# Transformer block: Fourier and mLSTM mixing, then product-key expert lookup

A Trainium2 kernel in raw Bass, and a series of changes to it. Each change is traced through the code, then its result is given.

The kernel runs one block on 256 tokens of width 2048: modulation, an input projection, an mLSTM mixer of eight heads beside a four-group Fourier mixer, an output projection with residual, and a retrieval stage that gathers rows of two expert tables. PE, ACT, DVE, Pool and SP each run their own program, and named semaphores order them. PE writes eight PSUM banks that are reused phase by phase. ACT and DVE copy them out and raise counts such as `fn1_free`, `num_free` and `yT_ready` that PE waits for before it refills a bank. Large buffers such as `H`, `qh` and `ring` are reused under several views, for example `yT` in the first 4096 columns of `H`.

## The inputs

The reference program's inputs, by name, type and shape:

~~~text
x: float32 [1, 256, 2048]
c: float32 [1, 2048]
ctx: float32 [1, 256, 2048]
c_ctx: float32 [2048]
w_mod: float32 [1, 2048, 12288]
b_mod: float32 [1, 12288]
g_norm_mix: float32 [1, 2048]
g_norm_ffn: float32 [1, 2048]
w_in: float32 [1, 2048, 4128]
b_gate: float32 [1, 32]
conv_qk: float32 [1, 3, 3, 1024]
g_fourier: float32 [1, 1024]
g_mlstm: float32 [1, 1024]
w_out: float32 [1, 2048, 2048]
w_query: float32 [1, 2048, 2048]
sub_keys: float32 [1, 8, 2, 128, 128]
expert_u: float32 [1, 16384, 2048]
expert_v: float32 [1, 16384, 2048]
g_final: float32 [2048]
~~~

## The kernel

This version passes the check below. Parts that the changes do not touch are left out, as marked.

~~~python
from contextlib import ExitStack
import numpy as np
import concourse.bass as bass
from concourse import mybir
from concourse.alu_op_type import AluOpType as ALU
F32 = mybir.dt.float32
U32 = mybir.dt.uint32
ACT = mybir.ActivationFunctionType
AX_X = mybir.AxisListType.X
P = 128
D = 2048
KB = D // P
T = 256
TB = T // P
GRID_W = 64
ROWS = T // GRID_W
CH = 512
KH = KB // 2
FW = D // 2
FG = 4
GW = FW // FG
MH = 8
DV = 128
DK = 64
EPS = 1e-6
PH = 8
NK = 128
TOPK = 16
FAR = -1e30
LOWEST = -3e38
HALF = T // 2 + 1
SINES = T // 2 - 1
SCORE_BANKS = ((0, 1), (2, 7))
FN_BANKS = ((5, 6), (0, 1))
ROW_SUM_BEHIND = [20, 31]
SPREAD_ORDER = (0, 1, 2, 3)
RANKS = TB * PH * TOPK
BLOCK_RANKS = PH * TOPK
EARLY_SLOTS = (4, 7, 8, 6) * 5
MIDDLE_SLOTS = (2, 3, 0, 1, 4, 7, 8, 6)
LATE_SLOTS = (2, 3, 0, 1, 4, 6, 5)
FIRST_SLOTS = EARLY_SLOTS + 2 * MIDDLE_SLOTS
LEAD = 40
FIRST_V = 9
LAG = 4
U_SLOTS, V_SLOTS = 9, 7
CLOSING = 24
SOFT_FIRST = 3
SOFT_AT = {16: 3, 36: 4, 60: 5} | {g * TOPK + 3: g + 1 for g in range(5, TB * PH - 1)}
NORM_AT = {52: 3, 64: 4, 77: 5} | {g * TOPK + TOPK // 2: g + 1 for g in range(5, TB * PH - 1)}
Y_BLOCKS = [*range(KB // 2, KB), *range(KB // 2)]
Y_BANKS = (0, 1, 3, 4, 0, 1, 3, 4, 4, 5, 6, 3, 4, 5, 6, 3)
Y_BEFORE = (None, None, None, None, 0, 1, 2, 3, 7, None, None, 6, 8, 9, 10, 11)
HALVES = (1, 0)
KEY_BANKS = (0, 1, 4, 5)
H2T_BANKS = ((4, 5, 6, 7), (4, 5, 4, 5))
PICK_STEPS = 24
C_ID = 0
C_DFT = C_ID + P
C_MASK = C_DFT + 2 * CH
C_IOTA = C_MASK + 2 * P
C_ONE = C_IOTA + 16
C_EPS = C_ONE + 32
C_ZERO = C_EPS + 1
C_SEL = C_ZERO + P
C_GATE = C_SEL + 2
C_ALL = C_GATE + 104
V_C = 0
V_B = 32
V_G = 64
V_CONV = 80
V_ALL = V_CONV + 72
W_IN_CHUNKS = [3, 2, 4, 5, 6, 7, 0, 1]
GATE_ROWS = [0, 64, 32, 96]
NG = 104
MODB = 16
MODB_SCAN, MODB_LATE = 8, 12
QUARTERS, MODA_K = 4, KB // 4
MODA_BANKS = (0, 5)
X_BANK = 6
def u_slot(r):
    n = len(FIRST_SLOTS)
    return FIRST_SLOTS[r] if r < n else LATE_SLOTS[(r - n) % len(LATE_SLOTS)]
def lag_behind(u):
    return LAG if u < RANKS - CLOSING else LAG - (u - (RANKS - CLOSING)) // (CLOSING // LAG)
U_BEFORE = [max((p for p in range(r) if u_slot(p) == u_slot(r)), default=None) for r in range(RANKS)]
U_LOADS = [sum(u_slot(p) == u_slot(r) for p in range(r + 1)) for r in range(RANKS)]
def constants():
# ... lines 89 to 101 left out
    c[1::32, C_SEL + 1] = 1.0
    for g, r in enumerate(GATE_ROWS):
        for part in range(4):
            for h in range(MH):
                c[32 * part + g * MH + h, C_GATE + r + h] = 1.0
    return c
def build(nc, x, c, ctx, c_ctx, w_mod, b_mod, g_norm_mix, g_norm_ffn, w_in, b_gate, conv_qk,
          g_fourier, g_mlstm, w_out, w_query, sub_keys, expert_u, expert_v, g_final, consts, out):
    with ExitStack() as stack:
        def sb(name, shape, dt=F32):
            return stack.enter_context(nc.sbuf_tensor(name, shape, dt))
        def sem(name):
            return stack.enter_context(nc.semaphore(name))
        ps = stack.enter_context(nc.psum_tensor("ps", [P, 8, CH], F32))
        ring = sb("ring", [P, 8, D])
        A = sb("A", [P, TB, D])
        B = sb("B", [P, TB, D])
        H = sb("H", [P, KB, CH])
        KT = sb("KT", [P, 4, 2 * T])
        QT = sb("QT", [P, 4, T])
        VX = sb("VX", [P, 4, MH, DV + 1])
        modrow = sb("modrow", [P, D])
        gy = sb("gy", [P, D])
        K = sb("K", [P, C_ALL])
        wg = sb("wg", [P, KB, 4 * MH])
        acc = sb("acc", [P, 4, CH])
        qh = sb("qh", [P, 2, 4, T])
# ... lines 129 to 147 left out
        W = [ringf[:, i * KH * CH:(i + 1) * KH * CH].rearrange("p (k n) -> p k n", k=KH)
             for i in range(4)]
        WA = [ringf[:, i * KH * CH:(i + 1) * KH * CH].rearrange("p (k n) -> p k n", k=MODA_K)
# ... lines 151 to 154 left out
        WO = [halves_of(W[1]), halves_of(W[0]),
# ... lines 156 to 162 left out
        WE = [KT[:], *(t.rearrange("p (k n) -> p k n", k=4) for t in (
# ... lines 164 to 172 left out
        sines = qh[:].rearrange("p a b t -> p (a b t)")[:, 0:4 * SINES].rearrange(
            "p (r b n) -> p r b n", r=2, b=TB)
        yT = Hf[:, 0:4096].rearrange("p (k t) -> p k t", k=KB)
        ga1, sh2 = Hf[:, 4096:6144], Hf[:, 6144:8192]
        ga2 = KTf[:, 0:D]
        sc2 = qh[:].rearrange("p a b t -> p (a b t)")
        g2 = VXf[:, 0:D]
        h2T = yT
        keys_raw = gy[:].rearrange("p (h n) -> p h n", h=2 * PH)
        keysT = modrow[:].rearrange("p (h n) -> p h n", h=2 * PH)
# ... lines 183 to 198 left out
        neg_dram = nc.dram_tensor("neg_rows", (2, MH, T), F32, kind="Internal").ap()
        mod_dram = nc.dram_tensor("mod_rows", (4, D), F32, kind="Internal").ap()
        names = """ym_ready picked pick_step ld_id ld_const ld_we ld_c ld_rows ld_x ld_ctx ld_wg ld_bg ld_gy ld_bm
        ld_x2 ld_gffn st_mod ld_ga1 ld_sc2 ld_sh2 ld_ga2 ld_keys ld_gfin bg_zero silu_c vec_psum vec_ready vecz_zero vecz_ready moda_free
        modcol_psum mod_ready ssq std rstd xn_ready xT_psum ht_act ht_dve w_free m_free row_sum
# ... lines 204 to 209 left out
        S = {n: sem(n) for n in names}
# ... lines 211 to 218 left out
        def chain(engine, name):
            count = [0]
            def link(ins):
                count[0] += 1
                ins.then_inc(S[name], 1)
                engine.wait_ge(S[name], count[0])
            return link
        def dve_chain(engine):
            def steps(n):
                count = [0]
                def step(ins):
                    count[0] += 1
                    assert count[0] <= PICK_STEPS
                    ins.then_inc(S["pick_step"], 1)
                    engine.wait_ge(S["pick_step"], n * PICK_STEPS + count[0])
                return step
# ... lines 235 to 237 left out
        def _(sp):
            sp.dma_start(ident, consts[:, C_ID:C_ID + P]).then_inc(S["ld_id"], 16)
            def load(piece, src, kh, n0):
                sp.dma_start(W[piece % 2], src[kh * KH * P:(kh + 1) * KH * P, n0].rearrange(
                    "(k p) n -> p k n", p=P)).then_inc(w_ld[piece % 2], 16)
# ... lines 243 to 253 left out
            def load_early(q):
                c0 = W_IN_CHUNKS[0] * CH
                sp.dma_start(WE[q], wi[4 * q * P:4 * (q + 1) * P, c0:c0 + CH].rearrange(
                    "(k p) n -> p k n", p=P)).then_inc(S["ld_we"], 16)
# ... lines 258 to 275 left out
            for piece in range(8):
                n, kh = piece // 2, HALVES[piece % 2]
                if piece == 2:
                    sp.wait_ge(S["num_done"], 4 * MH)
                if piece >= 3:
                    sp.wait_ge(S["w_free"], 32 + piece - 2)
# ... lines 282 to 285 left out
            def load_query(n, kh):
                base, loaded = (2, q_ld) if n % 2 == 0 else (0, w_ld)
                sp.dma_start(W[base + kh], w_query[0][kh * KH * P:(kh + 1) * KH * P,
                                                      n * CH:(n + 1) * CH].rearrange(
                    "(k p) n -> p k n", p=P)).then_inc(loaded[kh], 16)
# ... lines 291 to 305 left out
        def _(pool):
# ... lines 307 to 322 left out
            def load(m, kh):
                pool.dma_start(W[2 + kh], wm[kh * KH * P:(kh + 1) * KH * P,
                                             bass.ds(m * CH + 2 * D, CH)].rearrange(
                    "(k p) n -> p k n", p=P)).then_inc(m_ld[kh], 16)
            for kh in range(2):
                load(0, kh)
            def load_from(m0, m1):
                with pool.Fori(m0, m1) as m:
                    for kh in range(2):
                        pool.wait_ge(S["m_free"], m * 2 + (kh - 1))
                        load(m, kh)
# ... lines 334 to 338 left out
            def store_row(r):
                pool.dma_start(mod_dram[r:r + 1, :].rearrange("a (j c) -> (a j) c", j=4),
                               modrow[0:P:32, r * CH:(r + 1) * CH]).then_inc(S["st_mod"], 16)
            def spread(r, dst, loaded):
                store_row(r)
                pool.wait_ge(S["st_mod"], 16 * (SPREAD_ORDER.index(r) + 1))
                pool.dma_start(dst, mod_dram[r:r + 1, :].to_broadcast([P, D])
                               ).then_inc(S[loaded], 16)
            pool.wait_ge(S["row_free"], 2)
            pool.wait_ge(S["w_free"], 32)
            spread(0, ga1, "ld_ga1")
            pool.wait_ge(S["num_done"], 4 * MH)
            pool.dma_start(B[:, 0, :], x[0, 0:P, :]).then_inc(S["ld_x2"], 16)
            pool.wait_ge(S["fn2_done"], FG)
            spread(1, sh2, "ld_sh2")
            load_from(MODB_LATE, MODB_LATE + 1)
            pool.wait_ge(S["ym_ready"], 1)
            pool.dma_start(B[:, 1, :], x[0, P:2 * P, :]).then_inc(S["ld_x2"], 16)
            pool.dma_start(g2, g_norm_ffn.to_broadcast([P, D])).then_inc(S["ld_gffn"], 16)
            pool.wait_ge(S["row_free"], 3)
            spread(2, sc2, "ld_sc2")
            load_from(MODB_LATE + 1, MODB)
# ... lines 361 to 363 left out
            pool.wait_ge(S["g2_ready"], 1)
            pool.wait_ge(S["row_free"], 4)
            store_row(3)
            pool.wait_ge(S["keys_psum"], 16)
            def load_last_rows():
                pool.wait_ge(S["u_free"], len(FIRST_SLOTS))
                pool.wait_ge(S["st_mod"], 16 * 4)
                pool.dma_start(ga2, mod_dram[3:4, :].to_broadcast([P, D])).then_inc(S["ld_ga2"], 16)
                pool.dma_start(gy[:], g_final.rearrange("(a d) -> a d", a=1).to_broadcast([P, D])
                               ).then_inc(S["ld_gfin"], 16)
            def gather(table, rows_, rank, loaded):
                nc.gpsimd.indirect_dma_start(
                    rows_, None, table,
                    bass.IndirectOffsetOnAxis(ap=eidx[:, rank:rank + 1], axis=0)
                ).then_inc(loaded, 16)
            def gather_u(r):
                if r % TOPK == 0:
                    pool.wait_ge(S["picked"], r // TOPK + 1)
                if U_BEFORE[r] is not None:
                    pool.wait_ge(S["u_free"], U_BEFORE[r] + 1)
                gather(expert_u[0], u_rows[u_slot(r)], r, u_ld[u_slot(r)])
            def gather_v(r):
                if r >= V_SLOTS:
                    pool.wait_ge(S["pair_free"], r - V_SLOTS + 1)
                gather(expert_v[0], v_rows[r % V_SLOTS], r, v_ld[r % V_SLOTS])
# ... lines 389 to 414 left out
        def _(act):
            link = chain(act, "act")
            nc_a = nc.scalar
            def channel_bank(g):
                return ps[:, (2, 7)[g % 2], :].rearrange("p (b n) -> p b n", b=TB)
            def sines_out(g):
                act.wait_ge(S["fn2_done"], g + 1)
                if g >= 2:
                    act.wait_ge(S["fn2_free"], g - 1)
                bank = channel_bank(g)
                nc_a.copy(sines[:, g % 2], bank[:, :, HALF:T])
                nc_a.copy(A[:, :, g * GW:g * GW + HALF:HALF - 1], bank[:, :, 0:HALF:HALF - 1]
                          ).then_inc(S["fn_sines"], 1)
            def squares(g):
                act.wait_ge(S["fn2_free"], g + 1)
                for b in range(TB):
                    ins = nc_a.activation(fn_junk[:, ((g % 2) * 2 + b) * GW:((g % 2) * 2 + b + 1) * GW],
                                          A[:, b, g * GW:(g + 1) * GW], ACT.Square,
                                          accum_out=st[:, 8 + b * FG + g:9 + b * FG + g])
                ins.then_inc(S["fn_squares"], 1)
            act.dma_start(rows[0:KB, 0:P], c[0].rearrange("(k p) -> k p", p=P)).then_inc(S["ld_c"], 16)
# ... lines 436 to 445 left out
            act.wait_ge(S["ld_const"], 16)
            for i, (tile, loaded) in enumerate(((B, "ld_ctx"), (A, "ld_x"))):
                act.wait_ge(S[loaded], 32)
                for b in range(TB):
# ... lines 450 to 463 left out
            act.wait_ge(S["gate_parts_psum"], 1)
            nc_a.copy(gate_parts, ps[:, 0, :]).then_inc(S["gate_parts_ready"], 1)
            act.wait_ge(S["ld_bg"], 64)
            act.wait_ge(S["gates_psum"], 1)
            nc_a.activation(gsb[:], ps[0:NG, 0, :], ACT.Identity, bias=bg[:]
                            ).then_inc(S["proj_free"], 1)
            group = 1
            for i, n in enumerate(W_IN_CHUNKS[:4]):
                act.wait_ge(S["w_free"], 16 + 2 * (i + 1))
                for j in range(4):
# ... lines 474 to 478 left out
                    else:
                        h0 = (n - 4) * 4
                        dst = VX[:, j, h0:h0 + 4, 0:DV]
                        src = bank.rearrange("p (h d) -> p h d", h=4)
                    nc_a.copy(dst, src).then_inc(S["proj_free"], 1)
                    group += 1
                if n == 2:
# ... lines 486 to 489 left out
            for b in range(4):
                ins = nc_a.activation(VX[:, b, :, DV:DV + 1], K[:, C_ONE:C_ONE + MH].unsqueeze(2),
                                      ACT.Copy)
            ins.then_inc(S["ones_v"], 1)
# ... lines 494 to 500 left out
            for d in range(2):
                act.dma_start(neg_dram[d], negm[32 * d:32 * d + MH, :]).then_inc(S["st_neg"], 16)
            nc_a.activation(t2[:, T:2 * T], t2[:, T:2 * T], ACT.Exp, scale=-1.0
                            ).then_inc(S["thr_ready"], 1)
            def load_maxima(h):
                act.dma_start(mb[:, h % 4], neg_dram[:, h:h + 1, :].rearrange("d a t -> a d t")
                              .to_broadcast([P, 2, T])).then_inc(mb_ld[h % 4], 16)
# ... lines 508 to 510 left out
            act.wait_ge(S["uT_ready"], 1)
            for h in range(MH):
                if 1 <= h <= 4:
                    act.wait_ge(S["exp_done"], 2 * h)
                    load_maxima(h + 3)
                if h % 2 == 1:
# ... lines 517 to 520 left out
                    for b in range(TB):
                        if n >= 6:
                            ins = nc_a.activation(A[:, b, col:col + CH], ps[:, 5 + b, :], ACT.Sigmoid)
                        else:
                            ins = nc_a.copy(A[:, b, col:col + CH], ps[:, 5 + b, :])
                        ins.then_inc(S["proj_free"], 1)
                act.wait_ge(S["diag_in"], 2 * (h + 1))
                for d in range(2):
# ... lines 529 to 534 left out
                    nc_a.activation(w[:, off, cols], m_row[:, cols], ACT.Exp,
                                    bias=uT[:, off, r:r + 1])
                    for b in range(2):
                        ins = nc_a.activation(w[:, 2 + b, b * P:(b + 1) * P],
                                              w[:, 2 + b, b * P:(b + 1) * P], ACT.Exp)
                    ins.then_inc(S["exp_done"], 1)
            for g in range(FG):
                act.wait_ge(S["fn1_done"], g + 1)
                if g >= 2:
                    act.wait_ge(S["fn2_done"], g - 1)
                for b in range(2):
                    src = ps[:, FN_BANKS[g % 2][b], :]
                    to = pts[:, g % 2, b]
                    cos, sin = src[:, 0:HALF], src[:, HALF:2 * HALF]
                    nc_a.mul(to[:, 0:HALF], cos, 1.0 / T)
                    nc_a.mul(to[:, HALF:T], cos[:, T - HALF:0:-1], 1.0 / T)
                    nc_a.mul(to[:, T:T + HALF], sin, -1.0 / T)
                    nc_a.mul(to[:, T + HALF:2 * T], sin[:, T - HALF:0:-1], 1.0 / T
                             ).then_inc(S["fn1_free"], 1)
                if g == 1:
                    act.wait_ge(S["hsq"], 1)
                    nc_a.activation(st[:, 40:56], st[:, 16:32], ACT.Sqrt, bias=eps, scale=1.0 / DV
                                    ).then_inc(S["std"], 1)
                if g >= 2:
                    squares(g - 2)
                if g >= 1:
                    sines_out(g - 1)
            squares(FG - 2)
            sines_out(FG - 1)
            squares(FG - 1)
            act.wait_ge(S["fn_squares"], FG)
            nc_a.activation(st[:, 32:40], st[:, 8:16], ACT.Sqrt, bias=eps, scale=1.0 / GW
                            ).then_inc(S["std"], 1)
            for i, k in enumerate(Y_BLOCKS):
                act.wait_ge(S["yT_psum"], i + 1)
                nc_a.copy(yT[:, k, :], ps[:, Y_BANKS[i], 0:T]).then_inc(S["yT_ready"], 1)
            def square_x1(n, b):
                act.wait_ge(S["x1_ready"], TB * n + b + 1)
                cols = slice(n * CH, (n + 1) * CH)
                nc_a.activation(A[:, b, cols], B[:, b, cols], ACT.Square,
                                accum_out=st[:, 16 + 4 * b + n:17 + 4 * b + n]
                                ).then_inc(S["ssq2"], 1)
            def std_x1(b):
                act.wait_ge(S["ssq2"], 7 + b)
                link(nc_a.activation(st[:, 48 + 4 * b:52 + 4 * b], st[:, 16 + 4 * b:20 + 4 * b],
                                     ACT.Identity, scale=1.0 / D, accum_out=st[:, b:b + 1]))
                nc_a.activation(st[:, 2 + b:3 + b], st[:, b:b + 1], ACT.Sqrt, bias=eps
                                ).then_inc(S["std2"], 1)
            def h2T_out(b, i):
                act.wait_ge(S["h2T_psum"], 4 * b + i + 1)
                nc_a.copy(h2T[:, 4 * i:4 * i + 4, b * P:(b + 1) * P],
                          ps[:, H2T_BANKS[b][i], :].rearrange("p (k t) -> p k t", k=4)
                          ).then_inc(S["h2T_ready"], 1)
            for n in range(3):
                for b in range(TB):
                    square_x1(n, b)
            square_x1(3, 0)
            std_x1(0)
            act.wait_ge(S["st_mod"], 16 * 4)
            for i in range(4):
                act.wait_ge(S["keys_psum"], 4 * (i + 1))
                nc_a.copy(keysT[:, 4 * i:4 * i + 4, :],
                          ps[:, KEY_BANKS[i], :].rearrange("p (h n) -> p h n", h=4)
                          ).then_inc(S["keys_ready"], 1)
# ... lines 599 to 602 left out
            def qtok_out(b, h):
                act.wait_ge(S["qtok_psum"], 2 * b + h + 1)
                nc_a.copy(qtok[:, h, :], ps[:, h, 0:T]).then_inc(S["qtok_ready"], 1)
            def qT_out(b, h):
                act.wait_ge(S["qT_psum"], 2 * b + h + 1)
                nc_a.copy(qh[:, 0, 2 * h:2 * h + 2, b * P:(b + 1) * P],
                          ps[:, 2 + h, 0:T].rearrange("p (i t) -> p i t", i=2)
                          ).then_inc(S["qT_ready"], 1)
            def head_scores_out(b, h):
                act.wait_ge(S["score_psum"], 2 * b + h + 1)
                o = b * 2 * PH * NK + h * 2 * NK
                nc_a.copy(sc[:, o:o + 2 * NK], ps[:, 6 + h, 0:2 * NK]).then_inc(S["score_ready"], 1)
            qtok_out(0, 0)
            h2T_out(1, 0)
# ... lines 617 to 629 left out
            def soft_of(g):
                act.wait_ge(S["picked"], g + 1)
                nc_a.activation(soft[:, g * TOPK:(g + 1) * TOPK], topd[:, g * TOPK:(g + 1) * TOPK],
                                ACT.Exp, accum_out=sums[:, g:g + 1]).then_inc(S["exp_ready"], 1)
            for n in range(1, 4):
                act.wait_ge(S["w_free"], 40 + 2 * (n + 1))
                for i in range(2):
                    nc_a.copy(qh[:, n % 2, 2 * i:2 * i + 2, :],
                              ps[:, 2 * (n % 2) + i, :].rearrange("p (j t) -> p j t", j=2)
                              ).then_inc(S["q_free"], 1)
                for b in range(TB):
                    act.wait_ge(S["score_psum"], 2 + TB * n + b + 1)
                    o = b * 2 * PH * NK + n * CH
                    nc_a.copy(sc[:, o:o + CH], ps[:, 4 + 2 * (n % 2) + b, :]
                              ).then_inc(S["score_ready"], 1)
            for g in range(SOFT_FIRST):
# ... lines 646 to 677 left out
        def _(pe):
# ... lines 679 to 689 left out
            def partial_mod(q, part):
                if part == 0 and q >= 1:
                    pe.wait_ge(S["moda_free"], q)
                pe.wait_ge(a_ld[part], 32 * (q + 1))
                for k in range(MODA_K):
                    kk, g = part * MODA_K + k, 32 * k
                    for a, bank in enumerate(MODA_BANKS):
                        ins = mm(ps[g:g + 32, bank, :], vecz[:, kk, :],
                                 WA[part][:, k, a * CH:(a + 1) * CH],
# ... lines 699 to 710 left out
            def wait_ht(k):
                pe.wait_ge(S[("ht_act", "ht_dve")[k % 2]], k // 2 + 1)
# ... lines 713 to 763 left out
            def sum_gates():
                pe.wait_ge(S["gate_parts_ready"], 1)
                mm(ps[0:NG, 0, :], gate_sel, gate_parts, start=True, stop=True
                   ).then_inc(S["gates_psum"], 1)
            def sum_row(r):
                pe.wait_ge(S["m_free"], 8 * (r + 1))
                if r >= 1:
                    pe.wait_ge(S["row_free"], r)
                for j in range(4):
                    ins = mm(ps[32 * j:32 * j + 32, 7, :], ones32, acc[:, j, :], start=True, stop=True)
                ins.then_inc(S["row_sum"], 1)
            def project(i, kh, banks):
                n = W_IN_CHUNKS[i]
                pe.wait_ge(w_ld[kh], 16 * i)
                for j, number in enumerate(banks):
                    if kh == 0 and i < 4 and 4 * i + j + 1 >= 7:
                        pe.wait_ge(S["proj_free"], 4 * i + j + 1 - 6)
                    bank = ps[:, number, :]
# ... lines 782 to 792 left out
                    if (i, kh, j) == (1, 0, 0):
                        sum_gates()
                    if (step := 8 * i + 4 * kh + j) in ROW_SUM_BEHIND and i < 4:
                        sum_row(ROW_SUM_BEHIND.index(step))
            gate_parts_of_projection()
# ... lines 798 to 814 left out
            def scores_of_pair(pair):
                if pair >= 1:
                    pe.wait_ge(S["p_done"], 4 * pair)
                for b in range(4):
                    for odd in range(2):
# ... lines 820 to 823 left out
                ins.then_inc(S["s_done"], 1)
            def values(h):
                for d in range(2):
                    pe.wait_ge(S["p_done"], 2 * h + d + 1)
                    if h >= 1:
                        pe.wait_ge(S["num_free"], 2 * (h - 1) + d + 1)
                    for j in range(2):
                        blocks = [0, 1] + ([2] if j == 0 else [2, 3]) if d == 0 else \
                            [0, 1] + ([2, 3] if j == 0 else [3])
                        for i, b in enumerate(blocks):
                            ins = mm(ps[:, 3 + d, j * 256:j * 256 + DV + 1],
                                     wexp[:, d, b, j * P:(j + 1) * P], VX[:, b, h, :],
                                     start=i == 0, stop=i == len(blocks) - 1)
                        ins.then_inc(S["num_done"], 1)
            pe.wait_ge(S["proj_free"], 17)
            for h in range(MH):
                if h % 2 == 0:
                    pe.wait_ge(S["proj_free"], 17 + h)
# ... lines 842 to 844 left out
                else:
                    values(h - 1)
                if h == 0:
                    pe.wait_ge(S["row_free"], 2)
                if h % 2 == 0:
                    scores_of_pair(h // 2)
            def positions(g):
                if g >= 2:
                    pe.wait_ge(S["fn1_free"], 2 * (g - 1))
                for b in range(2):
                    for t in range(TB):
                        ins = mm(ps[:, FN_BANKS[g % 2][b], 0:2 * HALF],
                                 A[:, t, g * GW + b * P:g * GW + (b + 1) * P], dft_half[:, t],
                                 start=t == 0, stop=t == TB - 1)
                ins.then_inc(S["fn1_done"], 1)
            def channels(g):
                pe.wait_ge(S["fn1_free"], 2 * (g + 1))
                if g >= 2:
                    pe.wait_ge(S["fn2_free"], g - 1)
                for t in range(TB):
                    for part, first, n in ((0, 0, HALF), (1, 1, SINES)):
                        o = t * T + part * HALF
                        for b in range(2):
                            ins = mm(ps[:, (2, 7)[g % 2], o:o + n],
                                     pts[:, g % 2, b, part * T + t * P:part * T + (t + 1) * P],
                                     dft[:, b, part * T + first:part * T + first + n],
                                     start=b == 0, stop=b == 1)
                ins.then_inc(S["fn2_done"], 1)
            pe.wait_ge(S["proj_free"], 25)
            positions(0)
            pe.wait_ge(S["p_done"], 2 * (MH - 1))
            positions(1)
            pe.wait_ge(S["p_done"], 2 * MH)
            values(MH - 1)
            pe.wait_ge(S["row_free"], 2)
            for g in range(FG):
                if 2 <= g + 1 < FG:
                    positions(g + 1)
                channels(g)
            pe.wait_ge(S["ym_ready"], 1)
            pe.wait_ge(S["num_free"], 2 * MH)
            def transpose_y(i):
                if Y_BEFORE[i] is not None:
                    pe.wait_ge(S["yT_ready"], Y_BEFORE[i] + 1)
                for b in range(TB):
                    k = Y_BLOCKS[i]
                    ins = tr(ps[:, Y_BANKS[i], b * P:(b + 1) * P], A[:, b, k * P:(k + 1) * P], ident)
                ins.then_inc(S["yT_psum"], 1)
            def project_out(n, part, blocks=range(TB)):
                kh = HALVES[part]
                if part == 0 and n >= 2:
                    for b in range(TB):
                        pe.wait_ge(S["out_free"], TB * (n - 2) + b + 1)
                piece = 2 * n + part
                pe.wait_ge(o_ld[piece % 3], 32 * (piece // 3 + 1))
                for b in blocks:
                    for k in range(KH):
                        kk = kh * KH + k
                        ins = mm(ps[:, 2 * (n % 2) + b, :], yT[:, kk, b * P:(b + 1) * P],
                                 WO[piece % 3][k // 4][:, k % 4, :], start=part == 0 and k == 0,
                                 stop=part == 1 and k == KH - 1)
                if TB - 1 in blocks:
                    ins.then_inc(S["w_free"], 1)
                return ins
            for i in range(KB // 2):
                transpose_y(i)
            pe.wait_ge(S["yT_ready"], KB // 2)
            project_out(0, 0)
            sum_row(2)
            pe.wait_ge(S["y_ready"], 1)
            for i in range(KB // 2, KB):
                transpose_y(i)
            pe.wait_ge(S["yT_ready"], KB)
            for n in range(3):
                if n >= 1:
                    project_out(n, 0)
                project_out(n, 1)
            project_out(3, 0, (0,))
            project_out(3, 1, (0,)).then_inc(S["out_tb0"], 1)
            sum_row(3)
            pe.wait_ge(S["ld_keys"], 16)
            pe.wait_ge(S["out_free"], 6)
            for i in range(2 * PH):
                tr(ps[:, KEY_BANKS[i // 4], (i % 4) * P:(i % 4 + 1) * P], keys_raw[:, i, :], ident
                   ).then_inc(S["keys_psum"], 1)
            project_out(3, 0, (1,))
            project_out(3, 1, (1,))
            def transpose_h2(b, i):
                if i % 2 == 0:
                    pe.wait_ge(S["h2_ready"], 2 * b + i // 2 + 1)
                if b == 1 and i >= 2:
                    pe.wait_ge(S["h2T_ready"], 4 + i - 1)
                for k in range(4 * i, 4 * i + 4):
                    ins = tr(ps[:, H2T_BANKS[b][i], (k % 4) * P:(k % 4 + 1) * P],
                             A[:, b, k * P:(k + 1) * P], ident)
                ins.then_inc(S["h2T_psum"], 1)
            pe.wait_ge(S["row_free"], 4)
            pe.wait_ge(S["keys_ready"], 4)
            for i in range(4):
                transpose_h2(0, i)
            pe.wait_ge(S["h2T_ready"], 4)
            def query_head(b, h, first, last):
                for step in range(first, last):
# ... lines 948 to 950 left out
                    if k == 0:
                        pe.wait_ge(q_ld[kh], 16)
                        if part == 0 and b == 1:
                            pe.wait_ge(S["qtok_ready"], h + 1)
                    ins = mm(ps[:, h, 0:T], h2T[:, kk, b * P:(b + 1) * P],
# ... lines 956 to 959 left out
            def query_columns(b, h):
                pe.wait_ge(S["qtok_ready"], 2 * b + h + 1)
                cols = [tr(ps[:, 2 + h, i * P:(i + 1) * P], qtok[:, h, i * P:(i + 1) * P], ident)
                        for i in range(2)]
                cols[1].then_inc(S["qT_psum"], 1)
                return cols[0]
# ... lines 966 to 996 left out
            for n in range(1, 4):
                if n == 3:
                    pe.wait_ge(S["q_free"], 2)
                for part, kh in enumerate(HALVES):
                    if n == 2:
                        pe.wait_ge(q_ld[kh], 32)
# ... lines 1003 to 1005 left out
                    for j in range(4):
                        for k in range(KH):
                            kk = kh * KH + k
                            ins = mm(ps[:, 2 * (n % 2) + j // 2, (j % 2) * T:(j % 2 + 1) * T],
                                     wq[:, k, j * P:(j + 1) * P], h2T[:, kk, :],
                                     start=part == 0 and k == 0 and j % 2 == 0,
                                     stop=part == 1 and k == KH - 1, skip_group_check=True)
                    ins.then_inc(S["w_free"], 1)
                pe.wait_ge(S["q_free"], 2 * n)
# ... lines 1015 to 1038 left out
        def _(dve):
            v = nc.vector
            link = chain(dve, "dve")
            def modb_half(m, kh):
                dve.wait_ge(m_ld[kh], 16 * (m + 1))
                if m >= 4 and m % 4 == 0 and kh == 0:
                    dve.wait_ge(S["row_sum"], m // 4)
                for k in range(KH):
                    kk = kh * KH + k
                    a = acc[:, m % 4, :]
                    s = vec[:, kk:kk + 1]
                    if kk == 0:
                        ins = v.tensor_scalar(a, W[2 + kh][:, k, :], s, None, ALU.mult)
                    else:
                        ins = v.scalar_tensor_tensor(out=a, in0=W[2 + kh][:, k, :], scalar=s,
                                                     in1=a, op0=ALU.mult, op1=ALU.add)
                    if k == KH - 1:
                        ins.then_inc(S["m_free"], 1)
                        dve.wait_ge(S["m_free"], 2 * m + kh + 1)
                    else:
                        link(ins)
            def modb(m):
                modb_half(m, 0)
                modb_half(m, 1)
# ... lines 1063 to 1078 left out
            def collect_mod(q):
                dve.wait_ge(S["w_free"], 4 * q + 4)
                for a, bank in enumerate(MODA_BANKS):
                    o = a * D + q * CH
                    ins = v.tensor_copy(moda[:, o:o + CH], ps[:, bank, :])
                ins.then_inc(S["moda_free"], 1)
# ... lines 1085 to 1114 left out
            def row_out(r):
                dve.wait_ge(S["row_sum"], r + 1)
                row = modrow[:, r * CH:(r + 1) * CH]
                v.tensor_tensor(row, ps[:, 7, :], row, ALU.add).then_inc(S["row_free"], 1)
            def conv_k(j):
                taps = vec[:, V_CONV + 9 * (4 + j):V_CONV + 9 * (5 + j)]
# ... lines 1121 to 1152 left out
            def scans():
                dve.wait_ge(S["ln_ready"], 1)
                link(v.tensor_tensor(t1[:], t1[:], t2[:], ALU.subtract))
                link(v.memset(t2[:], 0.0))
                one = lambda r, n: K[r:r + MH, C_ONE:C_ONE + 1].to_broadcast([MH, n])
                c_rev = slice(T - 1, None, -1)
                l_rev = slice(2 * T - 1, T - 1, -1)
# ... lines 1160 to 1178 left out
            def conv_q(j):
                dve.wait_ge(S["proj_free"], 9)
                conv_grid(QT[:, j, :], qraw[:, j, :], vec[:, V_CONV + 9 * j:V_CONV + 9 * (j + 1)],
                          "qconv")
# ... lines 1183 to 1200 left out
            def diagonals(h):
                dve.wait_ge(mb_ld[h % 4], 16 * (h // 4 + 1))
                if h >= 1:
                    dve.wait_ge(S["num_done"], 4 * h)
                for d in range(2):
                    for b in range(2):
                        w = wexp[:, d, 2 + b, b * P:(b + 1) * P]
                        ins = v.scalar_tensor_tensor(
                            out=w, in0=mb[:, h % 4, d, b * P:(b + 1) * P],
                            scalar=uT[:, 2 + b, 32 * d + h:32 * d + h + 1],
                            in1=K[:, C_MASK + d * P:C_MASK + (d + 1) * P], op0=ALU.add, op1=ALU.add)
                    ins.then_inc(S["diag_in"], 1)
            def weigh(h):
                dve.wait_ge(S["s_done"], h // 2 + 1)
                for d in range(2):
                    dve.wait_ge(S["exp_done"], 2 * h + d + 1)
                    w = flat2(wexp[:, d])
                    runs = [(0, 768), (896, 1024)] if d == 0 else [(0, 640), (768, 1024)]
                    parts = []
                    for a, z in runs:
                        parts += [(a, min(z, 512)), (512, z)] if a < 512 < z else [(a, z)]
                    for a, z in parts:
                        bank = SCORE_BANKS[h % 2][a // 512]
                        ins = v.scalar_tensor_tensor(
                            out=w[:, a:z], in0=ps[:, bank, a % 512:(z - 1) % 512 + 1],
                            scalar=DK ** -0.5, in1=w[:, a:z], op0=ALU.mult, op1=ALU.mult)
                    ins.then_inc(S["p_done"], 1)
            def flat2(ap):
                return ap.rearrange("p s j -> p (s j)")
            def divide(h):
                for d in range(2):
                    dve.wait_ge(S["num_done"], 4 * h + 2 * d + 2)
                    num = ps[:, 3 + d, :].rearrange("p (j n) -> p j n", j=2)
                    den = num[:, :, DV:DV + 1]
                    r = 32 * d + h
                    q = small[:, 4 + 2 * d:6 + 2 * d].unsqueeze(2)
                    link(v.tensor_copy(q, den))
                    link(v.scalar_tensor_tensor(out=q, in0=q, scalar=-1.0, in1=q,
                                                op0=ALU.mult, op1=ALU.max))
                    link(v.tensor_tensor(q, q, uT[:, 4:6, r:r + 1], ALU.max))
                    link(v.reciprocal(q, q))
                    for j in range(2):
                        o = hm[:, j, h * DV:(h + 1) * DV]
                        s = small[:, 4 + 2 * d + j:5 + 2 * d + j]
                        if d == 0:
                            ins = v.tensor_scalar(o, num[:, j, 0:DV], s, None, ALU.mult)
                        else:
                            ins = v.scalar_tensor_tensor(out=o, in0=num[:, j, 0:DV], scalar=s, in1=o,
                                                         op0=ALU.mult, op1=ALU.add)
                    ins.then_inc(S["num_free"], 1)
                    dve.wait_ge(S["num_free"], 2 * h + d + 1)
            def squares_of_head(h):
                part = hm[:, :, h * DV:(h + 1) * DV]
                link(v.tensor_tensor(hsq_work, part, part, ALU.mult))
                ins = v.reduce_sum(hsq_sums[:, :, h], hsq_work, AX_X)
                if h == MH - 1:
                    ins.then_inc(S["hsq"], 1)
                else:
                    link(ins)
            def channel_sums(g):
                dve.wait_ge(S["fn_sines"], g + 1)
                cosines = ps[:, (2, 7)[g % 2], :].rearrange("p (b n) -> p b n", b=TB)[:, :, 1:HALF - 1]
                c0 = g * GW
                v.tensor_tensor(A[:, :, c0 + 1:c0 + HALF - 1], cosines, sines[:, g % 2], ALU.add)
                v.tensor_tensor(A[:, :, c0 + GW - 1:c0 + HALF - 1:-1], cosines, sines[:, g % 2],
                                ALU.subtract).then_inc(S["fn2_free"], 1)
            def weigh_gate(part):
                n = 6 + part
                dve.wait_ge(S["proj_free"], 17 + 2 * (W_IN_CHUNKS.index(n) - 3))
                dve.wait_ge(S["ld_gy"], 32)
                cols = slice(FW + part * CH, FW + (part + 1) * CH)
                for b in range(TB):
                    ins = v.tensor_tensor(A[:, b, cols], A[:, b, cols], gy[:, cols], ALU.mult)
                link(ins)
            diagonals(0)
            for h in range(MH):
                weigh(h)
                if h < MH - 1:
                    modb_half(MODB_SCAN + h // 2, h % 2)
                    diagonals(h + 1)
                divide(h)
                squares_of_head(h)
                if h in (3, 5):
                    weigh_gate(h // 2 - 1)
            def weigh_outputs(b):
                for h in range(MH):
                    a = A[:, b, FW + h * DV:FW + (h + 1) * DV]
                    ins = v.scalar_tensor_tensor(out=a, in0=hm[:, b, h * DV:(h + 1) * DV],
                                                 scalar=st[:, 40 + b * MH + h:41 + b * MH + h], in1=a,
                                                 op0=ALU.mult, op1=ALU.mult)
                return ins
            channel_sums(0)
            dve.wait_ge(S["std"], 3)
            link(v.reciprocal(st[:, 40:56], st[:, 40:56]))
            weigh_outputs(0)
            channel_sums(1)
            weigh_outputs(1).then_inc(S["ym_ready"], 1)
            channel_sums(2)
            channel_sums(3)
            modb_half(MODB_LATE - 1, 1)
            dve.wait_ge(S["std"], 4)
            link(v.reciprocal(st[:, 32:40], st[:, 32:40]))
            for b in range(TB):
                for g in range(FG):
                    a = A[:, b, g * GW:(g + 1) * GW]
                    ins = v.scalar_tensor_tensor(
                        out=a, in0=a, scalar=st[:, 32 + b * FG + g:33 + b * FG + g],
                        in1=gy[:, g * GW:(g + 1) * GW], op0=ALU.mult, op1=ALU.mult)
            ins.then_inc(S["y_ready"], 1)
            row_out(2)
            dve.wait_ge(S["ld_x2"], 32)
            dve.wait_ge(S["ld_ga1"], 16)
            def add_mixed(n, b):
                o = B[:, b, n * CH:(n + 1) * CH]
                s = xtmp[:, b * CH:(b + 1) * CH]
                v.tensor_tensor(s, ps[:, 2 * (n % 2) + b, :], ga1[:, n * CH:(n + 1) * CH],
                                ALU.mult).then_inc(S["out_free"], 1)
                dve.wait_ge(S["out_free"], 2 * n + b + 1)
                v.tensor_tensor(o, o, s, ALU.add).then_inc(S["x1_ready"], 1)
# ... lines 1320 to 1350 left out
            def pick(g, n):
                step = steps(n)
                def top16(values, indices, src, scratch):
                    dve.nop(nofuse=True)
                    step(v.max(values[:, 0:8], src))
                    dve.nop(nofuse=True)
                    v.max_index(indices[:, 0:8], values[:, 0:8], src)
                    step(v.match_replace(scratch, values[:, 0:8], src, LOWEST))
                    dve.nop(nofuse=True)
                    step(v.max(values[:, 8:16], scratch))
                    dve.nop(nofuse=True)
                    return v.max_index(indices[:, 8:16], values[:, 8:16], scratch)
                grid = [P, TOPK, TOPK]
                sq = lambda t: t.rearrange("p (a c) -> p a c", a=TOPK)
# ... lines 1365 to 1446 left out
INPUTS = ["x", "c", "ctx", "c_ctx", "w_mod", "b_mod", "g_norm_mix", "g_norm_ffn", "w_in", "b_gate",
          "conv_qk", "g_fourier", "g_mlstm", "w_out", "w_query", "sub_keys", "expert_u", "expert_v",
          "g_final"]
def kernel(**inputs):
# ... lines 1451 to 1455 left out
    args = [nc.dram_tensor(n, a.shape, mybir.dt.from_np(a.dtype), kind="ExternalInput").ap()
            for n, a in arrays.items()]
    out = nc.dram_tensor("out_x", (1, T, D), F32, kind="ExternalOutput").ap()
# ... lines 1459 to 1462 left out
~~~

## The check

Each version is built for the chip and then run in the instruction-level simulator with its race detector on. The run must end, and the outputs must be finite and agree with the reference within bounds. A version can fail by a data race (a PSUM bank conflict among them), a semaphore race, a deadlock, NaN or inf, wrong values, a read of memory that it has not written, or a refusal by the build. The simulator fills memory that was never written with NaN and refuses most reads of bytes that still belong to an earlier tile.

## Change 1, to the kernel above

~~~diff
--- before.py
+++ after.py
@@ -559,15 +559,19 @@
                     squares(g - 2)
                 if g >= 1:
                     sines_out(g - 1)
+            def yT_out(i):
+                act.wait_ge(S["yT_psum"], i + 1)
+                nc_a.copy(yT[:, Y_BLOCKS[i], :], ps[:, Y_BANKS[i], 0:T]).then_inc(S["yT_ready"], 1)
+            for i in range(KB // 2):
+                yT_out(i)
             squares(FG - 2)
             sines_out(FG - 1)
             squares(FG - 1)
             act.wait_ge(S["fn_squares"], FG)
             nc_a.activation(st[:, 32:40], st[:, 8:16], ACT.Sqrt, bias=eps, scale=1.0 / GW
                             ).then_inc(S["std"], 1)
-            for i, k in enumerate(Y_BLOCKS):
-                act.wait_ge(S["yT_psum"], i + 1)
-                nc_a.copy(yT[:, k, :], ps[:, Y_BANKS[i], 0:T]).then_inc(S["yT_ready"], 1)
+            for i in range(KB // 2, KB):
+                yT_out(i)
             def square_x1(n, b):
                 act.wait_ge(S["x1_ready"], TB * n + b + 1)
                 cols = slice(n * CH, (n + 1) * CH)
@@ -871,18 +875,6 @@
                                      start=b == 0, stop=b == 1)
                 ins.then_inc(S["fn2_done"], 1)
             pe.wait_ge(S["proj_free"], 25)
-            positions(0)
-            pe.wait_ge(S["p_done"], 2 * (MH - 1))
-            positions(1)
-            pe.wait_ge(S["p_done"], 2 * MH)
-            values(MH - 1)
-            pe.wait_ge(S["row_free"], 2)
-            for g in range(FG):
-                if 2 <= g + 1 < FG:
-                    positions(g + 1)
-                channels(g)
-            pe.wait_ge(S["ym_ready"], 1)
-            pe.wait_ge(S["num_free"], 2 * MH)
             def transpose_y(i):
                 if Y_BEFORE[i] is not None:
                     pe.wait_ge(S["yT_ready"], Y_BEFORE[i] + 1)
@@ -890,6 +882,22 @@
                     k = Y_BLOCKS[i]
                     ins = tr(ps[:, Y_BANKS[i], b * P:(b + 1) * P], A[:, b, k * P:(k + 1) * P], ident)
                 ins.then_inc(S["yT_psum"], 1)
+            positions(0)
+            pe.wait_ge(S["p_done"], 2 * (MH - 1))
+            positions(1)
+            values(MH - 1)
+            pe.wait_ge(S["row_free"], 2)
+            channels(0)
+            positions(2)
+            channels(1)
+            positions(3)
+            channels(2)
+            pe.wait_ge(S["ym_ready"], 1)
+            pe.wait_ge(S["num_free"], 2 * MH)
+            pe.wait_ge(S["fn1_free"], 2 * FG)
+            for i in range(KB // 2):
+                transpose_y(i)
+            channels(3)
             def project_out(n, part, blocks=range(TB)):
                 kh = HALVES[part]
                 if part == 0 and n >= 2:
@@ -900,15 +908,14 @@
                 for b in blocks:
                     for k in range(KH):
                         kk = kh * KH + k
+                        if n == 0 and part == 0 and b == 0:
+                            pe.wait_ge(S["yT_ready"], k + 1)
                         ins = mm(ps[:, 2 * (n % 2) + b, :], yT[:, kk, b * P:(b + 1) * P],
                                  WO[piece % 3][k // 4][:, k % 4, :], start=part == 0 and k == 0,
                                  stop=part == 1 and k == KH - 1)
                 if TB - 1 in blocks:
                     ins.then_inc(S["w_free"], 1)
                 return ins
-            for i in range(KB // 2):
-                transpose_y(i)
-            pe.wait_ge(S["yT_ready"], KB // 2)
             project_out(0, 0)
             sum_row(2)
             pe.wait_ge(S["y_ready"], 1)
@@ -1275,11 +1282,12 @@
             diagonals(0)
             for h in range(MH):
                 weigh(h)
+                if h >= 1:
+                    squares_of_head(h - 1)
                 if h < MH - 1:
                     modb_half(MODB_SCAN + h // 2, h % 2)
                     diagonals(h + 1)
                 divide(h)
-                squares_of_head(h)
                 if h in (3, 5):
                     weigh_gate(h // 2 - 1)
             def weigh_outputs(b):
@@ -1289,6 +1297,7 @@
                                                  scalar=st[:, 40 + b * MH + h:41 + b * MH + h], in1=a,
                                                  op0=ALU.mult, op1=ALU.mult)
                 return ins
+            squares_of_head(MH - 1)
             channel_sums(0)
             dve.wait_ge(S["std"], 3)
             link(v.reciprocal(st[:, 40:56], st[:, 40:56]))
~~~

The change moves the first eight `transpose_y` calls ahead of `channels(3)` and their ACT copies ahead of the last squares, makes `project_out(0, 0)` wait per block, and delays `squares_of_head` by one head. Two things are to be checked: whether banks 0 and 1 are fully copied out before `project_out(0, 0)` writes them, and whether `hsq` is raised only after all heads' `hsq_sums` are written.

`Y_BANKS` begins `(0, 1, 3, 4, 0, 1, 3, 4`, so bank 0 takes `transpose_y(0)` and `transpose_y(4)`. ACT's copies out of bank 0 raise `yT_ready` to 1 and to 5. On PE the `Y_BEFORE` waits for i = 4 to 7 ask for counts 1 to 4. `channels(3)` then waits only on `fn1_free` and `fn2_free`, which no `yT` copy raises.

`project_out(0, 0)` waits for its weights and then calls `pe.wait_ge(S["yT_ready"], k + 1)` at k = 0, a count of 1, and its matmul writes all 512 columns of bank 0. The highest count PE has waited for is 4, so the fifth copy may still be reading bank 0. The Trainium skill's PSUM page says a PE write and a ScalarE read on one bank and quadrant collide. Bank 1 is safe: the b = 1 matmuls follow the wait for 8.

`squares_of_head(h - 1)` covers heads 0 to 6 in the loop, each reduction waited for through `link`, and head 7 follows the loop and raises `hsq`. That place holds; the unordered pair on bank 0 does not.

Verdict: it fails with a data race.

Result: the version failed with a data race.

~~~text
PsumBankConflict: PSUM bank conflict (core 0): PE WRITE(ps) and the earlier Activation READ(ps) both use PSUM bank 0, partitions 0-31, and nothing orders them: the earlier instruction is Activation instruction #207 and engine PE is only synchronized with Activation instructions through #206. Two engines may not access one 2048-byte PSUM bank within the same 32-partition quadrant at the same time, reads included and whether or not their bytes overlap (here partitions 0-127 on Activation and 0-127 on PE): the bank is one single-ported RAM per partition and the hardware does not arbitrate. On trn2 the NEFF runs to completion and NRT reports TRAINIUM_NC_ERROR_TYPE_PSUM_COLLISION (NRT_EXEC_COMPLETED_WITH_ERR, code 1004), a colliding read can return corrupted data and a colliding Activation or DVE write is mostly dropped; measured for every pairing of a PE write, an Activation read or write and a DVE read or write in one block, clean across quadrants and across banks. Order the two with a semaphore wait, or put them on different banks. (neuron-cc's scheduler fences such pairs, in a pass concourse does not run; Tile serializes the accesses to each PSUM bank.)
[cut]
~~~

## Change 2, to the kernel above

This one passes the check and is taken as given; a later change starts from it.

~~~diff
--- before.py
+++ after.py
@@ -559,15 +559,19 @@
                     squares(g - 2)
                 if g >= 1:
                     sines_out(g - 1)
+            def yT_out(i):
+                act.wait_ge(S["yT_psum"], i + 1)
+                nc_a.copy(yT[:, Y_BLOCKS[i], :], ps[:, Y_BANKS[i], 0:T]).then_inc(S["yT_ready"], 1)
+            for i in range(KB // 2):
+                yT_out(i)
             squares(FG - 2)
             sines_out(FG - 1)
             squares(FG - 1)
             act.wait_ge(S["fn_squares"], FG)
             nc_a.activation(st[:, 32:40], st[:, 8:16], ACT.Sqrt, bias=eps, scale=1.0 / GW
                             ).then_inc(S["std"], 1)
-            for i, k in enumerate(Y_BLOCKS):
-                act.wait_ge(S["yT_psum"], i + 1)
-                nc_a.copy(yT[:, k, :], ps[:, Y_BANKS[i], 0:T]).then_inc(S["yT_ready"], 1)
+            for i in range(KB // 2, KB):
+                yT_out(i)
             def square_x1(n, b):
                 act.wait_ge(S["x1_ready"], TB * n + b + 1)
                 cols = slice(n * CH, (n + 1) * CH)
~~~

## Change 3, on top of change 2

This one passes the check and is taken as given; some later changes start from it.

~~~diff
--- before.py
+++ after.py
@@ -49,7 +49,7 @@
 SOFT_AT = {16: 3, 36: 4, 60: 5} | {g * TOPK + 3: g + 1 for g in range(5, TB * PH - 1)}
 NORM_AT = {52: 3, 64: 4, 77: 5} | {g * TOPK + TOPK // 2: g + 1 for g in range(5, TB * PH - 1)}
 Y_BLOCKS = [*range(KB // 2, KB), *range(KB // 2)]
-Y_BANKS = (0, 1, 3, 4, 0, 1, 3, 4, 4, 5, 6, 3, 4, 5, 6, 3)
+Y_BANKS = (3, 4, 5, 6, 3, 4, 5, 6, 4, 5, 6, 3, 4, 5, 6, 3)
 Y_BEFORE = (None, None, None, None, 0, 1, 2, 3, 7, None, None, 6, 8, 9, 10, 11)
 HALVES = (1, 0)
 KEY_BANKS = (0, 1, 4, 5)
@@ -875,18 +875,6 @@
                                      start=b == 0, stop=b == 1)
                 ins.then_inc(S["fn2_done"], 1)
             pe.wait_ge(S["proj_free"], 25)
-            positions(0)
-            pe.wait_ge(S["p_done"], 2 * (MH - 1))
-            positions(1)
-            pe.wait_ge(S["p_done"], 2 * MH)
-            values(MH - 1)
-            pe.wait_ge(S["row_free"], 2)
-            for g in range(FG):
-                if 2 <= g + 1 < FG:
-                    positions(g + 1)
-                channels(g)
-            pe.wait_ge(S["ym_ready"], 1)
-            pe.wait_ge(S["num_free"], 2 * MH)
             def transpose_y(i):
                 if Y_BEFORE[i] is not None:
                     pe.wait_ge(S["yT_ready"], Y_BEFORE[i] + 1)
@@ -894,6 +882,22 @@
                     k = Y_BLOCKS[i]
                     ins = tr(ps[:, Y_BANKS[i], b * P:(b + 1) * P], A[:, b, k * P:(k + 1) * P], ident)
                 ins.then_inc(S["yT_psum"], 1)
+            positions(0)
+            pe.wait_ge(S["p_done"], 2 * (MH - 1))
+            positions(1)
+            values(MH - 1)
+            pe.wait_ge(S["row_free"], 2)
+            channels(0)
+            positions(2)
+            channels(1)
+            positions(3)
+            channels(2)
+            pe.wait_ge(S["ym_ready"], 1)
+            pe.wait_ge(S["num_free"], 2 * MH)
+            pe.wait_ge(S["fn1_free"], 2 * FG)
+            for i in range(KB // 2):
+                transpose_y(i)
+            channels(3)
             def project_out(n, part, blocks=range(TB)):
                 kh = HALVES[part]
                 if part == 0 and n >= 2:
@@ -904,15 +908,14 @@
                 for b in blocks:
                     for k in range(KH):
                         kk = kh * KH + k
+                        if n == 0 and part == 0 and b == 0:
+                            pe.wait_ge(S["yT_ready"], k + 1)
                         ins = mm(ps[:, 2 * (n % 2) + b, :], yT[:, kk, b * P:(b + 1) * P],
                                  WO[piece % 3][k // 4][:, k % 4, :], start=part == 0 and k == 0,
                                  stop=part == 1 and k == KH - 1)
                 if TB - 1 in blocks:
                     ins.then_inc(S["w_free"], 1)
                 return ins
-            for i in range(KB // 2):
-                transpose_y(i)
-            pe.wait_ge(S["yT_ready"], KB // 2)
             project_out(0, 0)
             sum_row(2)
             pe.wait_ge(S["y_ready"], 1)
@@ -1279,6 +1282,8 @@
             diagonals(0)
             for h in range(MH):
                 weigh(h)
+                if h >= 1:
+                    squares_of_head(h - 1)
                 if h < MH - 1:
                     modb_half(MODB_SCAN + h // 2, h % 2)
                     diagonals(h + 1)
~~~

## Change 4, to the kernel above

~~~diff
--- before.py
+++ after.py
@@ -890,6 +890,22 @@
                     k = Y_BLOCKS[i]
                     ins = tr(ps[:, Y_BANKS[i], b * P:(b + 1) * P], A[:, b, k * P:(k + 1) * P], ident)
                 ins.then_inc(S["yT_psum"], 1)
+            positions(0)
+            pe.wait_ge(S["p_done"], 2 * (MH - 1))
+            positions(1)
+            values(MH - 1)
+            pe.wait_ge(S["row_free"], 2)
+            channels(0)
+            positions(2)
+            channels(1)
+            positions(3)
+            channels(2)
+            pe.wait_ge(S["ym_ready"], 1)
+            pe.wait_ge(S["num_free"], 2 * MH)
+            pe.wait_ge(S["fn1_free"], 2 * FG)
+            for i in range(KB // 2):
+                transpose_y(i)
+            channels(3)
             def project_out(n, part, blocks=range(TB)):
                 kh = HALVES[part]
                 if part == 0 and n >= 2:
@@ -1275,11 +1291,12 @@
             diagonals(0)
             for h in range(MH):
                 weigh(h)
+                if h >= 1:
+                    squares_of_head(h - 1)
                 if h < MH - 1:
                     modb_half(MODB_SCAN + h // 2, h % 2)
                     diagonals(h + 1)
                 divide(h)
-                squares_of_head(h)
                 if h in (3, 5):
                     weigh_gate(h // 2 - 1)
             def weigh_outputs(b):
@@ -1289,6 +1306,7 @@
                                                  scalar=st[:, 40 + b * MH + h:41 + b * MH + h], in1=a,
                                                  op0=ALU.mult, op1=ALU.mult)
                 return ins
+            squares_of_head(MH - 1)
             channel_sums(0)
             dve.wait_ge(S["std"], 3)
             link(v.reciprocal(st[:, 40:56], st[:, 40:56]))
~~~

The change inserts a `positions`, `values`, `channels` and `transpose_y` sequence after the definition of `transpose_y`, keeping the existing calls, and delays `squares_of_head` by one head. Two things are to be checked: whether every `positions` call reads `A` while it holds the Fourier input and no engine writes it, and whether `yT_psum` reaches `i + 1` exactly when block `Y_BLOCKS[i]` is in `Y_BANKS[i]`.

The kept sequence ends with PE waiting for `ym_ready` and `num_free`; `ym_ready` is raised after `channel_sums(0)` and `channel_sums(1)` have written their results within `A` columns 0 to 511. The inserted `positions(0)` and `positions(1)` come later, so `A` no longer holds the Fourier input there, although these reads are ordered behind those writes.

The inserted transposes raise `yT_psum` to 8 and the kept loop raises it to 16 with blocks 8 to 15 again. Count 9 then stands for bank 0, while ACT copies `Y_BANKS[8]`, bank 4. PE reaches this fault later than the next one.

Between them `values(MH - 1)` runs a second time. Its waits, `p_done` 15 and 16 and `num_free` 13 and 14, are already met. The first run raised `num_done` to 8 × 4 = 32, and that is what Pool waits for before `pool.dma_start(B[:, 0, :], x[0, 0:P, :])`. In the printed lines only `values` raises `num_done`; its operands are `VX`, a separate tensor, and `wexp`, 2 × 4 × 256 = 2048 columns, so the wait releases `wexp`. No printed PE line waits on `ld_x2`, so PE's second read of those bytes is unordered with the DMA's write.

Verdict: it fails with a data race.

Result: the version failed with a data race.

~~~text
RaceCondition: Single-core race (core 0)
READ(B) without proper synchronization with prior op WRITE(B) that updates ld_x2 to 16, but this READ only waited on ld_x2 >= 0. The prior op is SDMA packets on SWDGE queue 0 (qPoolDynamic) engines 0,1,2,3,4,5,6,7,8,9,10,11,12,13,14,15 (#37 on engine 0).
Prior Instruction I-267 :  PL DMACopy wait:S[num_done]>=32 out=[dt.float32@B_set:[[4096, 128], [1, 2048]]] in=[dt.float32@in_x_set:[[2048, 128], [1, 2048]]] queue=qPoolDynamic mode=Copy oob_is_err=True cce_op=AluOpType.bypass single_packet=False ant_dge_precooked=False  update:S[ld_x2]+=16
[cut]
~~~

## Change 5, on top of change 3

~~~diff
--- before.py
+++ after.py
@@ -570,8 +570,9 @@
             act.wait_ge(S["fn_squares"], FG)
             nc_a.activation(st[:, 32:40], st[:, 8:16], ACT.Sqrt, bias=eps, scale=1.0 / GW
                             ).then_inc(S["std"], 1)
-            for i in range(KB // 2, KB):
-                yT_out(i)
+            for i, k in enumerate(Y_BLOCKS):
+                act.wait_ge(S["yT_psum"], i + 1)
+                nc_a.copy(yT[:, k, :], ps[:, Y_BANKS[i], 0:T]).then_inc(S["yT_ready"], 1)
             def square_x1(n, b):
                 act.wait_ge(S["x1_ready"], TB * n + b + 1)
                 cols = slice(n * CH, (n + 1) * CH)
@@ -1288,7 +1289,6 @@
                     modb_half(MODB_SCAN + h // 2, h % 2)
                     diagonals(h + 1)
                 divide(h)
-                squares_of_head(h)
                 if h in (3, 5):
                     weigh_gate(h // 2 - 1)
             def weigh_outputs(b):
@@ -1298,6 +1298,7 @@
                                                  scalar=st[:, 40 + b * MH + h:41 + b * MH + h], in1=a,
                                                  op0=ALU.mult, op1=ALU.mult)
                 return ins
+            squares_of_head(MH - 1)
             channel_sums(0)
             dve.wait_ge(S["std"], 3)
             link(v.reciprocal(st[:, 40:56], st[:, 40:56]))
~~~

The change makes ACT's second `yT` loop run over all of `Y_BLOCKS`, removes `squares_of_head(h)` from the head loop and adds `squares_of_head(MH - 1)` after it. Two things are to be checked: whether each `yT_ready` count stands for the block its waiter needs, copied from a bank still holding it, and whether `squares_of_head` covers every head before `hsq` is raised.

The eight `yT_out` calls have already raised `yT_ready` to 8 when the second loop starts again at i = 0. Its first wait asks for `yT_psum` 1, long passed, and its copy moves `Y_BANKS[0]`, bank 3, into `yT[:, 8, :]`. Bank 3 was refilled by `transpose_y(4)`, so it no longer holds block 8.

PE goes from `channels(3)` straight to `project_out(0, 0)`, whose k = 0 matmuls read `yT` block 8 behind `yT_ready` 1 and, for b = 1, 8. The last PE event ACT has waited for is `fn2_done` 4 in `sines_out(3)`, raised by `channels(3)`, ahead of those matmuls. No ACT wait covers them, so the repeated copy writes block 8 of `yT`, in `H`, while PE may be reading it. A later fault follows: `pe.wait_ge(S["yT_ready"], KB)` is met by the repeats of blocks 8 to 15. The overwrite of block 8 comes first, with the first repeated copy.

On DVE the loop calls `squares_of_head` for heads 0 to 6, each through `link`, and head 7 after the loop raises `hsq`. That place holds; the write to `H` is unordered.

Verdict: it fails with a data race.

Result: the version failed with a data race.

~~~text
RaceCondition: Single-core race (core 0)
WRITE(H) without proper synchronization with prior op READ(H) which is PE instruction #859, but this WRITE is only synchronized with PE instructions through #858.
Prior Instruction I-5691 :  PE Matmult wait:S[yT_ready]>=1 out=[dt.float32@ps_set:[[4096, 128], [1, 512]]] in=[dt.float32@ring_set+4096:[[16384, 128], [1, 512]], dt.float32@H_set+2048:[[8192, 128], [1, 128]]] start_tensor_calc=True stop_tensor_calc=False tile_size=(128, 128) tile_position=(0, 0) 
Current Instruction I-2682 : ACT TensorCopy wait:S[yT_psum]>=1 out=[dt.float32@H_set+2048:[[8192, 128], [1, 256]]] in=[dt.float32@ps_set+1536:[[4096, 128], [1, 256]]]  update:S[yT_ready]++1
~~~

## Change 6, on top of change 3

~~~diff
--- before.py
+++ after.py
@@ -1288,7 +1288,6 @@
                     modb_half(MODB_SCAN + h // 2, h % 2)
                     diagonals(h + 1)
                 divide(h)
-                squares_of_head(h)
                 if h in (3, 5):
                     weigh_gate(h // 2 - 1)
             def weigh_outputs(b):
@@ -1298,6 +1297,7 @@
                                                  scalar=st[:, 40 + b * MH + h:41 + b * MH + h], in1=a,
                                                  op0=ALU.mult, op1=ALU.mult)
                 return ins
+            squares_of_head(MH - 1)
             channel_sums(0)
             dve.wait_ge(S["std"], 3)
             link(v.reciprocal(st[:, 40:56], st[:, 40:56]))
~~~

The change removes `squares_of_head(h)` from the end of the head loop and adds `squares_of_head(MH - 1)` after the loop, before `channel_sums(0)`. Two things are to be checked: whether each head's `hm` is complete and unchanged when its `squares_of_head` call reads it, and whether `hsq` is raised once, after all of `hsq_sums`, without depending on work ACT does after waiting for it.

`divide(h)` ends each d with `dve.wait_ge(S["num_free"], 2 * h + d + 1)`, a wait on its own last write to `hm`; DVE's queue is strict FIFO (the Trainium skill, PSUM page). After d = 1 all of head h's columns are stored. `squares_of_head(h - 1)` comes one trip later, behind `weigh(h)`, which writes `wexp`, and in two trips behind `weigh_gate`, which writes `A`. `divide(h)` writes `hm` only in columns from `h * DV` on and comes afterwards. Head 7 is squared after the loop, behind `num_free` 16. Every head is complete and unchanged when read.

The loop's calls cover heads 0 to 6, each reduction waited for through `link`; `squares_of_head(MH - 1)` is the single call that raises `hsq`, so all sums are stored by then. ACT waits for `hsq` in trip g = 1. What the last call needs comes earlier: `divide(7)` needs `num_done` 32 from `values(7)`, which needs `p_done` 16, and `weigh(7)` needs `exp_done` 16 from ACT's head loop. `channel_sums(0)`, which needs `fn_sines` 1 from behind ACT's wait, stands after the call on DVE, so no circle forms.

Verdict: it passes the check.

Result: the version passed the check.
